# A change to a kernel

A Trainium2 kernel in Tile. Each change is traced through the code before it is run; then its result is given, and at the end why.

## The inputs

From the reference program:

~~~python
D_MODEL = 1024
BATCH = 1
SEQ = 512
DEPTH = 1
N_MIXERS = 2
RMS_EPS = 1e-6
DN_HEAD_DIM = 128
DN_HEADS = D_MODEL // DN_HEAD_DIM
DN_WIDTH = DN_HEADS * DN_HEAD_DIM
DN_CONV = 4
DN_CHUNK = 64
DN_IN = 4 * DN_WIDTH + 2 * DN_HEADS
SWA_HEAD_DIM = 64
SWA_HEADS = D_MODEL // SWA_HEAD_DIM
SWA_KV_HEADS = SWA_HEADS // 8
SWA_GROUP = SWA_HEADS // SWA_KV_HEADS
SWA_QKV = (SWA_HEADS + 2 * SWA_KV_HEADS) * SWA_HEAD_DIM
WINDOW = 128
SWA_BLOCK = WINDOW
NUM_BUCKETS = 32
MAX_DISTANCE = 128
D_FF = 4 * D_MODEL
N_DN_LAYERS = (DEPTH + N_MIXERS - 1) // N_MIXERS
N_SWA_LAYERS = DEPTH // N_MIXERS
NSA_HEADS = 8
NSA_KV_GROUPS = 2
NSA_HPG = NSA_HEADS // NSA_KV_GROUPS
NSA_HEAD_DIM = 64
NSA_WIDTH = NSA_HEADS * NSA_HEAD_DIM
NSA_KV_WIDTH = NSA_KV_GROUPS * NSA_HEAD_DIM
CMP_BLOCK = 32
CMP_STRIDE = 16
CMP_HIDDEN = 128
SLC_BLOCK = 64
SLC_TOPK = 16
WINDOW_2 = 512
N_BRANCH = 3
FORCED_SCORE = 1.0e4
MLA_HEADS = 8
MLA_NOPE_DIM = 64
MLA_ROPE_DIM = 32
MLA_V_DIM = 64
Q_BLOCK = 128
def setup_inputs(seed=0):
    out = dict(first_inputs(seed))
    for name, value in second_inputs(seed + 1).items():
        if name != "x":
            out[name + "_2"] = value
    return out
def setup_inputs(seed=0):
    import zlib
    import numpy as np
    out = dict(_drawn_inputs(seed))
    spreads = {}
    factors = {'norm_mix': 2.87,
     'norm_mlp': 3.322,
     'norm_final': 3.005,
     'dn_norm_w': 4.762,
     'ada_b_2': 8.0,
     'norm_g_2': 8.0,
     'cmp_pos_2': 8.0,
     'cmp_k_w1_2': 7.184,
     'cmp_k_w2_2': 6.742,
     'q_norm_g_2': 8.0,
     'w_q_up_2': 3.256,
     'kv_norm_g_2': 8.0,
     'final_norm_g_2': 2.818}
    for name, (base, spread) in spreads.items():
        noise = np.random.default_rng([zlib.crc32(name.encode()), seed]).standard_normal(out[name].shape)
        drawn = base * np.exp(spread * noise) if base else spread * noise
        out[name] = __import__('jax').numpy.asarray(drawn.astype(out[name].dtype))
    for name, factor in factors.items():
        out[name] = (out[name] * factor).astype(out[name].dtype)
    return out
~~~

## The kernel

This version passes the check below. Parts that the changes do not touch are left out, as marked.

~~~python
import numpy as np
import concourse.bass as bass
from concourse import mybir
F32 = mybir.dt.float32
F32R = mybir.dt.float32r
BF16 = mybir.dt.bfloat16
I32 = mybir.dt.int32
AF = mybir.ActivationFunctionType
OP = mybir.AluOpType
AX = mybir.AxisListType
PSUM = bass.MemoryType.PSUM
DRAM = bass.MemoryType.DRAM
P = 128
S = 512
D = 1024
NT = S // P
KO = D // P
H = 8
FF = 4096
EPS = 1e-6
BIG = 1e30
NB2 = 25
ND2 = 16
NL16 = 5
NRAW = 2
ALL = slice(0, S)
class K:
    def __init__(self, tc, A, ctx):
        self.tc, self.nc, self.A = tc, tc.nc, A
        self.n = 0
        e = ctx.enter_context
        self.cp = e(tc.tile_pool(name="cst", bufs=1))
        self.wp = e(tc.tile_pool(name="wgt", bufs=3))
        self.lp = e(tc.tile_pool(name="l16", bufs=NL16))
        self.bp = e(tc.tile_pool(name="big", bufs=NB2))
        self.pp = e(tc.tile_pool(name="ps", bufs=4, space=PSUM))
        self.dp = e(tc.tile_pool(name="drm", bufs=1, space=DRAM))
# ... lines 38 to 41 left out
    def nm(self, s):
        self.n += 1
        return f"{s}_{self.n}"
    def phase(self, ctx, s):
        self.cp = ctx.enter_context(self.tc.tile_pool(name="c" + s, bufs=1))
        self.sp = ctx.enter_context(self.tc.tile_pool(name="s" + s, bufs=2))
    def const(self, name, shape, dt=F32, src=None, eng=None):
        t = self.cp.tile(list(shape), dt, tag=name, name=name)
        if src is not None:
            (eng or self.nc.sync).dma_start(out=t, in_=src)
        return t
    def b(self, s, shape=(P, 512), dt=F32):
        return self.bp.tile(list(shape), dt, tag="b2", name=self.nm(s))
    def d(self, s, shape=(P, 512), dt=F32):
        return self.bp.tile(list(shape), dt, tag="d2", name=self.nm(s), bufs=ND2)
    def big(self, s, shape, dt=F32):
        return self.lp.tile(list(shape), dt, tag="l16", name=self.nm(s))
    def sm(self, s, shape, bufs=2, dt=F32):
        return self.sp.tile(list(shape), dt, tag=s, name=self.nm(s), bufs=bufs)
    def mm(self, s="mm"):
        return self.pp.tile([P, 512], F32, tag="mm", name=self.nm(s))
    def tp(self, s="tp"):
        return self.pp.tile([P, 512], F32, tag="tp", name=self.nm(s), bufs=2)
    def xp(self, s="xp"):
        return self.pp.tile([P, 512], F32, tag="xp", name=self.nm(s), bufs=2)
    def raw(self, s="wraw"):
        return self.wp.tile([P, 1024], F32, tag="wraw", name=self.nm(s), bufs=NRAW)
    def rows(self, src, eng=None):
        t = [self.b("row") for _ in range(2)]
        for i in range(2):
            (eng or self.nc.gpsimd).dma_start(out=t[i], in_=src[i * 512:(i + 1) * 512].partition_broadcast(P))
        return t
    def unit(self, src):
# ... lines 75 to 78 left out
        hi = self.wp.tile([P, 1024], F32R, tag="whi", name=self.nm("whi"))
        lo = self.wp.tile([P, 1024], F32R, tag="wlo", name=self.nm("wlo"))
        dst = raw[:, :n]
        if len(src.shape) == 3:
            dst = dst.rearrange("p (k n) -> p k n", k=src.shape[1])
        nc.sync.dma_start(out=dst, in_=src)
        nc.scalar.copy(hi[:, :n], raw[:, :n])
        nc.vector.tensor_sub(lo[:, :n], raw[:, :n], hi[:, :n])
        return hi, lo
    def mm3(self, ps, l, r, start, stop):
        nc = self.nc
        nc.tensor.matmul(ps, l[0], r[0], start=start, stop=False)
        nc.tensor.matmul(ps, l[0], r[1], start=False, stop=False)
        nc.tensor.matmul(ps, l[1], r[0], start=False, stop=stop)
    def fm(self, ps, u, hT, ts=ALL):
        for k in range(KO):
            w = slice(k * P, (k + 1) * P)
            self.mm3(ps[:, ts], (u[0][:, w], u[1][:, w]), (hT[0][:, k, ts], hT[1][:, k, ts]), k == 0, k == KO - 1)
    def rstd(self, ss, n, out=None):
        nc, w = self.nc, ss.shape[1]
        t = self.sm("rst", [P, 32], 4)[:, :w]
        nc.gpsimd.tensor_scalar(t, ss, 1.0 / n, EPS, OP.mult, OP.add)
        if out is None:
            out = self.sm("rst2", [P, 32], 4)[:, :w]
        nc.gpsimd.tensor_tensor(out, t, self.mhalf[:, :w], OP.pow)
        return out
    def sq(self, xh, out):
        self.nc.scalar.activation(self.b("sq"), xh, AF.Square, accum_out=out)
    def ss(self, xc):
        t = self.sm("ss", [P, 2], 6)
        for g in range(2):
            self.sq(xc[:, g * 512:(g + 1) * 512], t[:, g:g + 1])
        self.nc.gpsimd.tensor_tensor(t[:, 0:1], t[:, 0:1], t[:, 1:2], OP.add)
        return t[:, 0:1]
# ... lines 113 to 126 left out
def deltanet(g, xd):
# ... lines 128 to 140 left out
    def gated(t, ps):
        nc.scalar.activation(t, ps, AF.Tanh, scale=0.5)
        nc.vector.scalar_tensor_tensor(t, t, 1.0, ps, OP.add, OP.mult)
    def z0(c):
        ps = g.mm("z0")
        for k in range(KO):
            u, o = uz[k // 3], (k % 3) * 272
            l = tuple(t[:, k, c * P:(c + 1) * P] for t in hT)
            g.mm3(ps[:, :272], l, (u[0][:, o:o + 272], u[1][:, o:o + 272]), k == 0, k == KO - 1)
        nc.vector.tensor_copy(ba[:, :, c], ps[:, :2 * H])
        z[c][0] = g.b("z")
        gated(z[c][0][:, 0:256], ps[:, 16:272])
# ... lines 153 to 165 left out
    U = H * NT
    v3 = lambda t: t.rearrange("p (h c) -> p h c", h=H)
    p3 = lambda t: t.rearrange("p (c j) -> p c j", c=NT)
    hs = lambda t, h: t[:, h * NT:(h + 1) * NT]
    sm = lambda s: g.sm(s, [P, U], 1)
    av, bv = ba[:, H:, :], ba[:, :H, :]
    beta = sm("beta")
    y, t0, t1, t2 = sm("gy"), sm("g0"), sm("g1"), sm("g2")
# ... lines 174 to 198 left out
    gcd = g.dp.tile([U, P], F32, name="gcd")
# ... lines 200 to 211 left out
    def decays(h):
        X = g.b("X")
        dl[h], du[h] = g.d("dl"), g.d("du")
        nc.gpsimd.tensor_tensor(p3(X), p3(egr[:, h, :]), hs(gcs, h).unsqueeze(2).to_broadcast([P, NT, P]), OP.subtract)
        mb = lambda m: m[:, None, :].to_broadcast([P, NT, P])
        nc.vector.tensor_tensor(p3(dl[h]), p3(X), mb(maskS), OP.add)
        nc.gpsimd.tensor_tensor(p3(du[h]), p3(X), mb(maskU), OP.subtract)
        nc.scalar.activation(dl[h], dl[h], AF.Exp, scale=-1.0)
        nc.scalar.activation(du[h], du[h], AF.Exp)
        nc.scalar.activation(egr[:, h, :], egr[:, h, :], AF.Exp)
    def conv_silu(col, s):
        u = g.unit(A["w_qkv"][col])
        ps = g.mm(s)
        g.fm(ps, u, hT)
        cv, t = g.b(s), g.b("th")
        nc.scalar.activation(cv, ps, AF.Copy, scale=convw[:, col, 3:4])
        for d in range(1, 4):
            nc.vector.scalar_tensor_tensor(cv[:, d:], ps[:, :S - d], convw[:, col, 3 - d:4 - d], cv[:, d:], OP.mult, OP.add)
        nc.scalar.activation(t, cv, AF.Tanh)
        nc.vector.scalar_tensor_tensor(cv, t, 1.0, cv, OP.add, OP.mult)
        return cv
    def tok(src, s):
        pt = g.tp(s)
        for c in range(NT):
            nc.tensor.transpose(pt[:, c * P:(c + 1) * P], src[:, c * P:(c + 1) * P], g.ident)
        return pt
    def colsq(pt, out):
        for c in range(NT):
            junk = g.sm("csq", [P, P], 2)
            nc.scalar.activation(junk, pt[:, c * P:(c + 1) * P], AF.Square, accum_out=out[:, c:c + 1])
    ssk, ssq, rnk, rnq = sm("ssk"), sm("ssq"), sm("rnk"), sm("rnq")
    s_b, s_l, s_r = sm("s_b"), sm("s_l"), sm("s_r")
    kdec = g.big("kdec", [P, H, S])
    qT, kT = [None] * H, [None] * H
    ldr = g.dp.tile([NT, U, 32, 32], F32, name="ldr")
    def system(h):
        q, k = qT[h], kT[h]
        colsq(tok(q, "qt"), hs(ssq, h))
        pt = tok(k, "kt")
        colsq(pt, hs(ssk, h))
        nc.vector.tensor_tensor(p3(kdec[:, h, :]), p3(pt), hs(e_end, h).unsqueeze(2).to_broadcast([P, NT, P]), OP.mult)
        for ss, rn in ((ssk, rnk), (ssq, rnq)):
            nc.gpsimd.tensor_scalar(hs(ss, h), hs(ss, h), EPS, None, OP.add)
            nc.gpsimd.tensor_tensor(hs(rn, h), hs(ss, h), g.mhalf[:, :NT], OP.pow)
            if ss is ssk:
                nc.gpsimd.tensor_tensor(hs(s_b, h), hs(beta, h), hs(rnk, h), OP.mult)
                nc.gpsimd.tensor_tensor(hs(s_l, h), hs(s_b, h), hs(rnk, h), OP.mult)
        pg, pa = g.xp("G"), g.xp("A")
        for c in range(NT):
            cs = slice(c * P, (c + 1) * P)
# ... lines 262 to 270 left out
        for b in range(NT):
            bs = slice(32 * b, 32 * b + 32)
            nc.scalar.dma_start(out=ldr[b, h * NT:(h + 1) * NT].rearrange("u r c -> r u c"), in_=p3(dl[h])[bs, :, bs])
    for h in range(H + 1):
        if h < H:
            qT[h] = conv_silu(h, "q")
        if h == 0:
            decays(0)
        if h < H:
            kT[h] = conv_silu(8 + h, "k")
        if 0 < h < H:
            decays(h)
        if h > 0:
            system(h - 1)
    nc.vector.scalar_tensor_tensor(s_r, s_l, -1.0, e_gc, OP.mult, OP.mult)
    def zcols(n0, n1, i, o, ks):
        w = n1 - n0
        pz = [g.mm("z") for _ in range(NT)]
        for k in range(KO):
            if k % ks == 0:
                if k:
                    yield
                u = g.unit(A["w_z"][:, k:k + ks, n0:n1])
            uo = (k % ks) * w
            for c in range(NT):
                l = tuple(t[:, k, c * P:(c + 1) * P] for t in hT)
                g.mm3(pz[c][:, :w], l, (u[0][:, uo:uo + w], u[1][:, uo:uo + w]), k == 0, k == KO - 1)
        for c in range(NT):
            if i:
                z[c][1] = g.d("z")
            gated(z[c][i][:, o:o + w], pz[c][:, :w])
    for _ in zcols(0, 256, 0, 256, 4):
        pass
    scr = g.big("scr", [P, 4096])
    BL, X, T32, Ys = (scr[:, i * 1024:(i + 1) * 1024] for i in range(4))
    T64, Y2s = scr[0:64, 0:2048], scr[0:64, 2048:4096]
    TT = g.big("TT", [P, U, P])
    nc.gpsimd.memset(TT.rearrange("p u j -> p (u j)"), 0.0)
    nc.scalar.dma_start(out=BL, in_=ldr.rearrange("b u r c -> (b u) (r c)"))
    nc.gpsimd.memset(X, 0.0)
    nc.gpsimd.memset(X[:, 0:1024:33], 1.0)
    B3, X3 = (t.rearrange("p (r c) -> p r c", r=32) for t in (BL, X))
    zc = zcols(256, 768, 1, 0, 2)
    for j in range(31):
        if j in (2, 9, 16):
            next(zc)
        n, w = 31 - j, j + 1
        t3 = Ys[:, :n * w].rearrange("p (r c) -> p r c", r=n)
        nc.vector.tensor_tensor(t3, B3[:, j + 1:, j:j + 1].to_broadcast([P, n, w]), X3[:, j:j + 1, :w].to_broadcast([P, n, w]), OP.mult)
        nc.vector.tensor_tensor(X3[:, j + 1:, :w], X3[:, j + 1:, :w], t3, OP.subtract)
    xdr = g.dp.tile([NT, U, 32, 32], F32, name="xdr")
    nc.scalar.dma_start(out=xdr.rearrange("b u r c -> (b u) (r c)"), in_=X)
    T3, Y3 = (t.rearrange("p (u c) -> p u c", u=U) for t in (T32, Ys))
    for b in range(NT):
        nc.scalar.dma_start(out=T3[32 * b:32 * b + 32], in_=xdr[b].rearrange("u r c -> r u c"))
    for b in range(NT):
        bs = slice(32 * b, 32 * b + 32)
        nc.vector.transpose(TT[bs, :, bs], T3[bs])
    T64v, Y2v = (t.rearrange("p (u c) -> p u c", u=U) for t in (T64, Y2s))
    nc.gpsimd.memset(T64v[0:32, :, 32:64], 0.0)
    nc.gpsimd.tensor_copy(T64v[0:32, :, 0:32], T3[0:32])
    nc.gpsimd.tensor_copy(T64v[32:64, :, 32:64], T3[32:64])
    Lu = lambda u: dl[u // NT][:, (u % NT) * P:(u % NT + 1) * P]
    def merge32(u0, HB=16):
        us = slice(u0, u0 + HB)
        py = g.xp("Y")
        y3 = py.rearrange("p (u c) -> p u c", u=HB)
        for u in range(HB):
            for m in (0, 64):
                a, b = slice(m, m + 32), slice(m + 32, m + 64)
                nc.tensor.matmul(y3[a, u, :], Lu(u0 + u)[b, a], TT[b, u0 + u, b], start=True, stop=True)
        for m in (0, 64):
            nc.scalar.copy(Y3[m:m + 32, us, :], y3[m:m + 32])
        pc, p0 = g.xp("C"), g.xp("C0")
        c3, q3 = (t.rearrange("p (u c) -> p u c", u=HB) for t in (pc, p0))
        for u in range(HB):
            for m in (0, 64):
                a = slice(m, m + 32)
                nc.tensor.matmul(c3[a, u, :], T3[a, u0 + u, :], Y3[a, u0 + u, :], start=True, stop=True)
            nc.tensor.matmul(q3[32:64, u, :], Y3[0:32, u0 + u, :], T3[0:32, u0 + u, :], start=True, stop=True)
        for m in (0, 64):
            nc.scalar.mul(TT[m:m + 32, us, m + 32:m + 64], c3[m:m + 32], -1.0)
        nc.vector.tensor_scalar(T64v[32:64, us, 0:32], q3[32:64], -1.0, None, OP.mult)
    def merge64(u0, HB=8):
        us = slice(u0, u0 + HB)
        py = g.xp("Y2")
        y3 = py[0:64].rearrange("p (u c) -> p u c", u=HB)
        for u in range(HB):
            nc.tensor.matmul(y3[:, u, :], Lu(u0 + u)[64:128, 0:64], TT[64:128, u0 + u, 64:128], start=True, stop=True)
        nc.scalar.copy(Y2v[:, us, :], y3)
        pc = g.xp("C2")
        c3 = pc[0:64].rearrange("p (u c) -> p u c", u=HB)
        for u in range(HB):
            nc.tensor.matmul(c3[:, u, :], T64v[:, u0 + u, :], Y2v[:, u0 + u, :], start=True, stop=True)
        nc.vector.tensor_scalar(TT[0:64, us, 64:128], c3, -1.0, None, OP.mult)
    for u0 in (0, 16):
        merge32(u0)
    for u0 in range(0, U, 8):
        merge64(u0)
    for _ in zc:
        pass
    vb = g.big("vb", [P, H, S])
    og = [None, None]
    st = [g.d("S") for _ in range(2)]
    sv = lambda h: st[h // 4][:, (h % 4) * P:(h % 4 + 1) * P]
    o2 = {}
    R, V = {}, {}
    def scan_a(c, h):
        cs, u = slice(c * P, (c + 1) * P), h * NT + c
        if c == 0:
            R[c, h] = vb[:, h, cs]
            return
        if h % 4 == 0:
            R[c, -1 - h // 4] = g.d("R")
        r = R[c, h] = R[c, -1 - h // 4][:, (h % 4) * P:(h % 4 + 1) * P]
        pk = g.mm("kS")
        nc.tensor.matmul(pk[:, :P], kT[h][:, cs], sv(h), start=True, stop=True)
        nc.vector.scalar_tensor_tensor(r, pk[:, :P], s_r[:, u:u + 1], vb[:, h, cs], OP.mult, OP.add)
    def scan_b(c, h):
        u = h * NT + c
        if h % 4 == 0:
            V[c, -1 - h // 4] = g.d("V")
        v = V[c, h] = V[c, -1 - h // 4][:, (h % 4) * P:(h % 4 + 1) * P]
        pv = g.mm("V")
        nc.tensor.matmul(pv[:, :P], TT[:, u, :], R[c, h], start=True, stop=True)
        nc.scalar.copy(v, pv[:, :P])
    def scan_c(c, h):
        cs, u = slice(c * P, (c + 1) * P), h * NT + c
        if h == 0:
            o2[c] = [g.b("o") for _ in range(2)] + [g.sm("oss", [P, H], 2)]
        v = V[c, h]
        po = g.xp("o")
        if c:
            nc.tensor.matmul(po[:, :P], qT[h][:, cs], sv(h), start=True, stop=False)
        if c < NT - 1:
            pS = g.mm("dS")
            nc.tensor.matmul(pS[:, :P], kdec[:, h, cs], v, start=True, stop=True)
        nc.tensor.matmul(po[:, :P], du[h][:, cs], v, start=(c == 0), stop=True)
        if c == 0:
            nc.vector.tensor_copy(sv(h), pS[:, :P])
        elif c < NT - 1:
            nc.vector.scalar_tensor_tensor(sv(h), sv(h), e_last[:, u:u + 1], pS[:, :P], OP.mult, OP.add)
        o = o2[c][h // 4][:, (h % 4) * P:(h % 4 + 1) * P]
        nc.vector.tensor_copy(o, po[:, :P])
        junk = g.sm("csq", [P, P], 2)
        nc.scalar.activation(junk, po[:, :P], AF.Square, accum_out=o2[c][2][:, h:h + 1])
    def scan_out(c):
        cs = slice(c * P, (c + 1) * P)
        if og[0] is None:
            og[:] = [g.big(f"og{i}", [P, H, S], F32R) for i in range(2)]
        rq, ss = rnq[:, c::NT], o2[c][2]
        t, rs = g.sm("ot", [P, H], 2), g.sm("ors", [P, H], 2)
        nc.gpsimd.tensor_tensor(t, rq, rq, OP.mult)
        nc.gpsimd.tensor_tensor(t, t, ss, OP.mult)
        nc.gpsimd.tensor_scalar(t, t, 1.0 / (P * P), EPS, OP.mult, OP.add)
        nc.gpsimd.tensor_tensor(rs, t, g.mhalf[:, :H], OP.pow)
        nc.gpsimd.tensor_tensor(rs, rs, rq, OP.mult)
        nc.gpsimd.tensor_scalar(rs, rs, 0.5 * P ** -0.5, None, OP.mult)
        for i in range(2):
            pt = g.tp("oT")
            for j in range(4):
                h, js = 4 * i + j, slice(j * P, (j + 1) * P)
                nc.vector.scalar_tensor_tensor(o2[c][i][:, js], o2[c][i][:, js], rs[:, h:h + 1], z[c][i][:, js], OP.mult, OP.mult)
                nc.tensor.transpose(pt[:, js], o2[c][i][:, js], g.ident)
            hi, lo = (t_[:, 4 * i:4 * i + 4, cs] for t_ in og)
            pv = pt.rearrange("p (h t) -> p h t", h=4)
            nc.scalar.activation(hi, pv, AF.Copy, scale=normw[:, 0:1])
            nc.vector.scalar_tensor_tensor(lo, pv, normw[:, 0:1], hi, OP.mult, OP.subtract)
    seq = [(c, h) for c in range(NT) for h in range(H)]
    def scan_step(i):
        if i < len(seq):
            scan_a(*seq[i])
        if 0 <= i - 1 < len(seq):
            scan_b(*seq[i - 1])
        if 0 <= i - 2 < len(seq):
            c, h = seq[i - 2]
            scan_c(c, h)
            if h == H - 1:
                scan_out(c)
    vs = {}
    for h in range(H + 1):
        if h < H:
            vs[h] = conv_silu(16 + h, "v")
        if h:
            nc.vector.tensor_tensor(p3(vb[:, h - 1, :]), p3(tok(vs.pop(h - 1), "vt")), hs(s_b, h - 1).unsqueeze(2).to_broadcast([P, NT, P]), OP.mult)
            scan_step(h - 1)
    for i in range(H, len(seq) + 2):
        scan_step(i)
    x1 = g.big("x1", [P, NT, D])
    for c in range(NT):
        nc.sync.dma_start(out=x1[:, c, :], in_=xd[c * P:(c + 1) * P, :])
    return x1, lambda evac: tm_gemm(g, A["dn_w_out"], lambda k, c: tuple(t[:, k, c * P:(c + 1) * P] for t in og), KO, evac, tail=3)
def tm_gemm(g, w, lT, nk, evac, k0=0, tail=1):
    for n in range(2):
        ns = slice(n * 512, (n + 1) * 512)
        ps = [g.mm("tm") for _ in range(NT)]
        nu = nk // 2
        last = nu - (tail if n else 1)
        def part(c, i, u):
            for k in (2 * i, 2 * i + 1):
                uo = (k % 2) * 512
                g.mm3(ps[c], lT(k, c), (u[0][:, uo:uo + 512], u[1][:, uo:uo + 512]), k == 0, k == nk - 1)
# ... lines 473 to 477 left out
        for c in range(NT):
            for i, u in enumerate(us):
                part(c, last + i, u)
            evac(c, n, ns, ps[c])
def split(g, src, hi, lo, gain=None):
    nc = g.nc
    if gain is None:
        nc.scalar.copy(hi, src)
        nc.vector.tensor_sub(lo, src, hi)
    else:
        nc.scalar.activation(hi, src, AF.Copy, scale=gain)
        nc.vector.scalar_tensor_tensor(lo, src, gain, hi, OP.mult, OP.subtract)
def mlp(g, x, out_proj, final, fill):
    nc, A = g.nc, g.A
    gain = g.rows(A["norm_mlp"])
    hT = [None, None]
    st = {}
    def evac(c, n, ns, ps):
        nc.vector.tensor_tensor(x[:, c, ns], x[:, c, ns], ps, OP.add)
        if n == 0:
            st[c] = g.sm("ss", [P, 2], 6)
        g.sq(x[:, c, ns], st[c][:, n:n + 1])
        if n == 1:
            if c == 0:
                hT[:] = [g.big(f"hT{i}", [P, KO, S], F32R) for i in range(2)]
            t = st[c]
            nc.gpsimd.tensor_tensor(t[:, 0:1], t[:, 0:1], t[:, 1:2], OP.add)
            g.norm_T(x[:, c, :], g.rstd(t[:, 0:1], D), gain, hT, c)
    out_proj(evac)
    if 'd_x1' in A: nc.sync.dma_start(out=A['d_x1'].rearrange('(c p) d -> p c d', p=P), in_=x)
    NH = FF // P // 2
    for half in range(2):
        hid = []
        def up(f, ps):
            t = g.b("rl")
            nc.scalar.activation(t, ps, AF.Relu)
            nc.vector.tensor_tensor(t, t, t, OP.mult)
            hl = [g.d("hid", dt=F32R), g.b("hid", dt=F32R)]
            split(g, t, *hl)
            hid.append(hl)
            if fill:
                fill.pop(0)()
        f0 = 0
        if half == 0:
            f0 = 3
            us = [g.unit(A["w_up"][f]) for f in range(f0)]
            pss = [g.mm("up") for _ in range(f0)]
            for ts in (slice(0, 256), slice(256, 512)):
                for u, ps in zip(us, pss):
# ... lines 527 to 529 left out
        for f in range(f0, NH):
            u = g.unit(A["w_up"][half * NH + f])
            ps = g.mm("up")
            g.fm(ps, u, hT)
            up(f, ps)
        def evac2(c, n, ns, ps):
            nc.vector.tensor_tensor(x[:, c, ns], x[:, c, ns], ps, OP.add)
            if half:
                final(c, n, ns)
        tm_gemm(g, A["w_down"], lambda k, c: tuple(t[:, c * P:(c + 1) * P] for t in hid[k]), NH, evac2, half * NH, tail=3 if half else 1)
NSA_SC = 0.125
TWO_PI = 2.0 * np.pi
PI_C = [6.28125, 0.0019350051879882812, 3.0199159819880037e-07, 2.0667027991e-13]
MAGIC = 12582912.0
# ... lines 544 to 550 left out
    def start():
        t = g.rows(A["c"])
        for i in range(2):
            th = g.b("th")
            nc.scalar.activation(th, t[i], AF.Tanh, scale=0.5)
            nc.vector.scalar_tensor_tensor(t[i], th, 1.0, t[i], OP.add, OP.mult)
        crs.extend(t)
    part = g.const("modp", [P, 24, 2])
    def piece(i):
        w = g.raw("ada")
        nc.sync.dma_start(out=w, in_=A["ada_w"][i])
        for h in range(2):
            hs = slice(h * 512, (h + 1) * 512)
            nc.vector.scalar_tensor_tensor(w[:, hs], w[:, hs], 0.5, crs[h], OP.mult, OP.mult, accum_out=part[:, i, h:h + 1])
    def finish():
        nc.vector.tensor_tensor(mod, part[:, :, 0], part[:, :, 1], OP.add)
        nc.vector.tensor_tensor(mod, mod, adab, OP.add)
        nc.vector.scalar_tensor_tensor(gn, mod[:, 8:16], 1.0, gn, OP.add, OP.mult)
        rows["shift"], rows["gain"] = row(mod[:, 0:8]), row(gn)
    def row(col):
        out = []
        for h in range(2):
            pg = g.xp("row")
            for j in range(4):
                k = 4 * h + j
                nc.tensor.matmul(pg[:, j * P:(j + 1) * P], col[:, k:k + 1].to_broadcast([P, P]), g.ident, start=True, stop=True)
            t = g.b("row")
            nc.scalar.copy(t, pg)
            out.append(t)
        return out
# ... lines 581 to 584 left out
def rope_tables(g, fill):
# ... lines 586 to 588 left out
    rd = g.dp.tile([P, S], F32, name="rope_d")
# ... lines 590 to 606 left out
        p3 = pt.rearrange("p (c f) -> p c f", c=NT)
# ... lines 608 to 610 left out
    def table(kind):
        out = []
        for r0, w in (((0, 32), (64, 32)), ((32, 16), (96, 16)))[kind]:
            t = g.b("trig")
            for i in range(P // w):
                nc.gpsimd.dma_start(out=t[i * w:(i + 1) * w, :], in_=rd[r0:r0 + w, :])
            out.append(t)
        return out
    return table, tt
def rope(g, a, b, tab, o1, o2, tmp):
    nc = g.nc
    sin, cos = tab
    t1, t2 = tmp
    nc.vector.tensor_tensor(o1, a, cos, OP.mult)
    nc.vector.tensor_tensor(t1, b, sin, OP.mult)
    nc.gpsimd.tensor_tensor(o1, o1, t1, OP.subtract)
    nc.vector.tensor_tensor(o2, b, cos, OP.mult)
    nc.vector.tensor_tensor(t2, a, sin, OP.mult)
    nc.gpsimd.tensor_tensor(o2, o2, t2, OP.add)
def block2(g, x, out):
    nc, A = g.nc, g.A
    fill = []
    G = type("G", (), {})()
# ... lines 634 to 637 left out
    def masks():
        st = [g.b("bfs") for _ in range(2)]
        for i, w in ((0, 512), (1, 256)):
            nc.gpsimd.dma_start(out=st[i][:, :w], in_=A["msk2"][:, i * 512:i * 512 + w])
            nc.vector.tensor_copy(bfc.rearrange("p m j -> p (m j)")[:, i * 512:i * 512 + w], st[i][:, :w])
        G.nf = g.rows(A["norm_final"])
        G.tabN = table(0)
# ... lines 645 to 654 left out
    st = {}
    def final(c, n, ns):
# ... lines 657 to 665 left out
        if c == 0:
            hT.extend(g.big(f"hT{i}", [P, KO, S], F32R) for i in range(2))
        s2 = g.sm("ss2", [P, 2], 4)
        nc.gpsimd.tensor_tensor(s2, t[:, 0:3:2], t[:, 1:4:2], OP.add)
# ... lines 670 to 677 left out
    def rest():
        block2_rest(g, x, out, hT, G, table, tabT, gate_row, identb, caus, bfc, val0, ones, eighth, qng, kvg)
    return fill, final, rest
def block2_rest(g, x, out, hT, G, table, tabT, gate_row, identb, caus, bfc, val0, ones, eighth, qng, kvg):
# ... lines 682 to 685 left out
    ut = [g.unit(A["w_tm"][:, k0:k1, :]) for k0, k1 in ((0, 3), (3, 6), (6, 8))]
    vs, vw = (g.b(s, [P, NT, P]) for s in ("vs", "vw"))
    gl = g.const("gl", [P, NT, 24])
    kr = g.const("kr", [P, NT, 32])
    for c in range(NT):
        ps = g.mm("tm2")
        for k in range(KO):
            u, o = ut[k // 3], (k % 3) * 312
            l = tuple(t[:, k, c * P:(c + 1) * P] for t in hT)
            g.mm3(ps[:, :312], l, (u[0][:, o:o + 312], u[1][:, o:o + 312]), k == 0, k == KO - 1)
        nc.scalar.copy(vs[:, c, :], ps[:, 0:128])
        nc.scalar.copy(vw[:, c, :], ps[:, 128:256])
        nc.vector.tensor_copy(gl[:, c, :], ps[:, 256:280])
# ... lines 699 to 701 left out
    def proj(i, s):
        ps = g.mm(s)
        g.fm(ps, g.unit(A["w_fm"][i]), hT)
        return ps
    def roped(pa, pb, tab, sc=None):
        o, t = [g.b("ro") for _ in range(2)], [g.b("rt") for _ in range(2)]
        rope(g, pa, pb, tab, o[0], o[1], t)
        parts = []
        for v in o:
            hl = [g.b("rp", dt=F32R) for _ in range(2)]
            split(g, v, hl[0], hl[1], sc)
            parts.append(hl)
        return parts
    kst = g.big("kst", [P, 2, 4, S], F32R)
    qst = g.big("qst", [P, H, S], F32R)
    pk = proj(0, "k"), proj(1, "k")
    kp = roped(*pk, tabN)
    for i in range(2):
        kd = g.dp.tile([2, 4, 32, S], F32, name=f"kd{i}")
        for half in range(2):
            nc.scalar.dma_start(out=kd[half].rearrange("i p t -> (i p) t"), in_=kp[half][i].bitcast(F32))
        for r in range(4):
            nc.scalar.dma_start(out=kst[r * 32:r * 32 + 32, i].bitcast(F32), in_=kd[r % 2].rearrange("i p t -> p i t"))
    for gr in range(2):
        pq = proj(2 + 2 * gr, "q"), proj(3 + 2 * gr, "q")
        qp = roped(*pq, tabN, eighth[:, 0:1])
        qd = g.dp.tile([4, 4, 32, S], F32, name=f"qd{gr}")
# ... lines 729 to 732 left out
    kcst, vblk = compressed(g, proj, tabN, fill)
    pcT = [None, None]
    def cmp_soft(gr, c):
        cs = slice(c * P, (c + 1) * P)
        if c == 0:
            pcT[gr] = g.b("pcT")
        pc = pcT[gr]
        ps = g.mm("sc")
        nc.tensor.matmul(ps[:, :P], identb, bfc[:, 2 + c, :], start=True, stop=False, skip_group_check=True)
        for i in range(4):
            h = 4 * gr + i
            for part in range(2):
                nc.tensor.matmul(ps[:, 32 * i:32 * i + 32], qst[:, h, cs], kcst[:, part, gr, :], start=False, stop=(part == 1), skip_group_check=True)
        p3 = ps[:, :P].rearrange("p (h n) -> p h n", h=4)
        m, sm_ = g.sm("cm", [P, 4], 3), g.sm("cs", [P, 4], 3)
        e = g.sm("ce", [P, 4, 32], 3)
        nc.vector.tensor_reduce(m, p3, axis=AX.X, op=OP.max)
        nc.vector.tensor_tensor(e, p3, m.unsqueeze(2).to_broadcast([P, 4, 32]), OP.subtract)
        nc.scalar.activation(e, e, AF.Exp)
        nc.vector.tensor_reduce(sm_, e, axis=AX.X, op=OP.add)
        nc.vector.reciprocal(sm_, sm_)
        gv = gl[:, c, 12 * gr:12 * gr + 12:3]
        if c == 0:
            nc.vector.scalar_tensor_tensor(sm_, sm_, val0[:, 0:1], gv, OP.mult, OP.mult)
        else:
            nc.vector.tensor_tensor(sm_, sm_, gv, OP.mult)
        nc.gpsimd.tensor_tensor(e, e, sm_.unsqueeze(2).to_broadcast([P, 4, 32]), OP.mult)
        pt = g.tp("pcT")
        nc.tensor.transpose(pt[:, :P], e.rearrange("p h n -> p (h n)"), g.ident)
        nc.scalar.copy(pc[:, cs], pt[:, :P])
    mix = [None] * 8
    zs = {}
    def soft(ps, ext, scale, f):
        m = g.sm("mx", [P, 1], 8)
        nc.vector.tensor_reduce(m, ps[:, :ext], axis=AX.X, op=OP.max, negate=True)
        if scale is None:
            scale = 1.0
        else:
            nc.gpsimd.tensor_tensor(m, m, scale, OP.mult)
        p = g.b("p")
        nc.scalar.activation(p[:, :ext], ps[:, :ext], AF.Exp, bias=m, scale=scale, accum_out=f)
        return p
    def pv(ps, vt, c, fs, po, start):
        ext = (c + 1) * P
        pts = []
        for p, f in zip(ps, fs):
            nc.vector.tensor_scalar(p[:, :ext], p[:, :ext], f, None, OP.mult)
        for i, p in enumerate(ps):
            pt = g.tp("pT")
            for kb in range(c + 1):
                nc.tensor.transpose(pt[:, kb * P:(kb + 1) * P], p[:, kb * P:(kb + 1) * P], g.ident)
            t = g.b("pT")
            (nc.scalar.copy if i else nc.vector.tensor_copy)(t[:, :ext], pt[:, :ext])
            pts.append(t)
        for kb in range(c + 1):
            for i, t in enumerate(pts):
                nc.tensor.matmul(po[i], vt(kb, i), t[:, kb * P:(kb + 1) * P], start=start and kb == 0, stop=kb == c, skip_group_check=True)
    def gate_z(i):
        pz = proj(11 + i, "z")
        t = zs[i] = g.b("z2")
        nc.scalar.activation(t, pz, AF.Tanh, scale=0.5)
        nc.vector.scalar_tensor_tensor(t, t, 1.0, pz, OP.add, OP.mult)
    def finish(po, i):
        z = zs.pop(i)
        nc.vector.scalar_tensor_tensor(z, po, 0.5, z, OP.mult, OP.mult)
        if 'd_mix' in A: nc.sync.dma_start(out=A['d_mix'][i], in_=z)
        mix[i] = [g.d("mix", dt=F32R) for _ in range(2)]
        split(g, z, *mix[i])
    acc, keep = {}, {}
    def nsa_s(pr, c):
        gr, ext, cs = pr // 2, (c + 1) * P, slice(c * P, (c + 1) * P)
        f4 = g.sm("f4", [P, 4], 3)
        pl = []
        for i in range(4):
            h, br = 2 * pr + i // 2, i % 2
            ps = g.mm("s")
            for part in range(2):
                nc.tensor.matmul(ps[:, :ext], qst[:, h, cs], kst[:, part, 2 * br + gr, :ext], start=(part == 0), stop=False, skip_group_check=True)
# ... lines 811 to 817 left out
    def nsa_o(pr, c):
        gr, cs = pr // 2, slice(c * P, (c + 1) * P)
        if c == 0:
            acc[pr] = g.xp("oN")
            nc.tensor.matmul(acc[pr], bfc[:, 2 + NT, :], bfc[:, 0:4, :].rearrange("p m j -> p (m j)"), start=True, stop=False, skip_group_check=True)
        po = acc[pr]
        pl, f4 = keep.pop((pr, c))
        for br in range(2):
            vt = (vs, vw)[br]
            pv([pl[br], pl[2 + br]], lambda kb, i: vt[:, kb, gr * 64:gr * 64 + 64], c, [f4[:, 2 * i + br:2 * i + br + 1] for i in range(2)],
               [po[i * 64:i * 64 + 64, cs] for i in range(2)], False)
        if c == NT - 1:
            nc.tensor.matmul(po, vblk[:, gr, pr % 2, :], pcT[gr], start=False, stop=True, skip_group_check=True)
            finish(po, pr)
    for gr in range(2):
        for c in range(NT):
            fill.append(lambda gr=gr, c=c: cmp_soft(gr, c))
        fill.append(lambda gr=gr: gate_z(2 * gr))
        fill.append(lambda gr=gr: gate_z(2 * gr + 1))
    M = mla(g, proj, roped, kr, table, tabT, qng, kvg, ones, soft, pv, finish, identb, caus, fill, gate_z)
    nsa = [(pr, c) for pr in range(4) for c in range(NT)]
    units = [(nsa_s, nsa_o, u) for u in nsa] + [(M.s, M.o, (p, c)) for p in range(4) for c in range(NT)]
    fill_at = spread(fill, len(units), M)
    j = 0
    for i in range(len(units) + 1):
        if i < len(units):
            units[i][0](*units[i][2])
        lim = fill_at[i] if i < len(fill_at) else len(fill)
        while j < lim:
            fill[j]()
# ... lines 848 to 853 left out
    def evac(c, n, ns, ps):
# ... lines 855 to 861 left out
        if n:
            nc.gpsimd.tensor_tensor(t[:, 0:1], t[:, 0:1], t[:, 1:2], OP.add)
            r = g.rstd(t[:, 0:1], D)
            for h in range(2):
                hs = slice(h * 512, h * 512 + 512)
                nc.vector.scalar_tensor_tensor(x[:, c, hs], x[:, c, hs], r, gfin[h], OP.mult, OP.mult)
                nc.sync.dma_start(out=out[c * P:(c + 1) * P, hs], in_=x[:, c, hs])
    tm_gemm(g, A["w_out_2"], lambda k, c: tuple(t[:, c * P:(c + 1) * P] for t in mix[k]), 8, evac, tail=3)
def spread(fill, n, M):
    need = {2: M.n_cmp0, 6: M.n_cmp0 + 2, 10: M.n_cmp1, 14: M.n_cmp1 + 2}
    need.update(M.need)
    out, lo = [], 0
    pts = sorted(need.items())
    for i in range(n):
        nxt = next(((u, v) for u, v in pts if u >= i), (n - 1, len(fill)))
        u, v = nxt
        v = max(v, lo)
        lo = lo + -(-(v - lo) // (u - i + 1))
        out.append(lo)
    return out
def compressed(g, proj, tabN, fill):
# ... lines 883 to 888 left out
    def one(j):
        pk = proj(6 + j, "kc")
        kd = g.b("kcd", [P, 2, 256])
        nc.scalar.copy(kd, pk.rearrange("p (i s) -> p s i", s=2))
        k2 = g.raw("kc2")[:, :768].rearrange("p (g i) -> p g i", g=3)
        nc.gpsimd.memset(k2[:, 2, :], 0.0)
        nc.gpsimd.tensor_copy(k2[:, 2, 0:16], cpos)
        for s in range(2):
            for gr in range(2):
                nc.scalar.dma_start(out=k2[64 * s:64 * s + 64, gr, :], in_=kd[64 * gr:64 * gr + 64, s, :])
        ph = g.mm("hid")
        for l in range(16):
            if l % 8 == 0:
                w1 = g.raw("w1")
                nc.sync.dma_start(out=w1, in_=A["cmp_w1"][j][:, l * P:(l + 8) * P])
            nc.tensor.matmul(ph[:, :93], w1[:, (l % 8) * P:(l % 8 + 1) * P], k2[:, :, l:l + 241:8], start=(l == 0), stop=(l == 15))
        bias = g.sm("hb", [P, 1], 2)
        nc.vector.tensor_copy(bias, ph[:, 62:63])
        hid, th = g.sm("hid", [P, 62], 2), g.sm("hth", [P, 62], 2)
        nc.vector.tensor_scalar(hid, ph[:, :62], bias, 0.5, OP.add, OP.mult)
        nc.scalar.activation(th, hid, AF.Tanh)
        nc.vector.scalar_tensor_tensor(hid, th, 1.0, hid, OP.add, OP.mult)
        po = g.mm("cmpo")
        if j == 0:
            for i in range(2):
                nc.tensor.matmul(po[0:32, 64 * i:64 * i + 62], w2[:, 0, 32 * i:32 * i + 32], hid, start=True, stop=True)
            v = lambda i: po[0:32, 64 * i:64 * i + 62].rearrange("p (g n) -> p g n", g=2)
            o = [g.sm("ko", [32, 2, 32], 2) for _ in range(2)]
            t = [g.sm("kt", [32, 2, 31], 2) for _ in range(2)]
            tab = tuple(tb[0:32, 31:512:16][:, None, :].to_broadcast([32, 2, 31]) for tb in tabN)
            for i in range(2):
                nc.vector.memset(o[i], 0.0)
            rope(g, v(0), v(1), tab, o[0][:, :, 0:31], o[1][:, :, 0:31], t)
            for i in range(2):
                hl = [g.sm("kp", [32, 2, 32], 4, F32R) for _ in range(2)]
                split(g, o[i], hl[0], hl[1])
                for part in range(2):
                    for d in range(2):
                        r = 64 * d + 32 * i
                        nc.scalar.dma_start(out=kcst[r:r + 32, part].bitcast(F32), in_=hl[part].bitcast(F32))
        else:
            for gr in range(2):
                for i in range(4):
                    nc.tensor.matmul(po[32 * i:32 * i + 31, 64 * gr:64 * gr + 64], hid[:, 31 * gr:31 * gr + 31], w2[:, 1, :], start=True, stop=True)
                for i in range(4):
                    nc.scalar.copy(vblk[32 * i:32 * i + 31, gr, i // 2, (i % 2) * 64:(i % 2) * 64 + 64], po[32 * i:32 * i + 31, 64 * gr:64 * gr + 64])
    fill.append(lambda: one(0))
    fill.append(lambda: one(1))
    return kcst, vblk
def mla(g, proj, roped, kr, table, tabT, qng, kvg, ones, soft, pv, finish, identb, caus, fill, gate_z):
    nc, A = g.nc, g.A
    M = type("M", (), {})()
# ... lines 941 to 943 left out
    def latent_q(i):
        ps = proj(8 + i, "cq")
        sq[i] = g.b("cqs")
        nc.scalar.activation(sq[i], ps, AF.Square)
        cq[i] = [g.b("cq", dt=F32R) for _ in range(2)]
        split(g, ps, cq[i][0], cq[i][1], qng[:, i:i + 1])
        if i == 0:
            return
        pr = g.tp("ssq")
        for c in range(NT):
            for j in range(2):
# ... lines 955 to 959 left out
    def latent_kv():
        ps = proj(10, "ckv")
        s_, raw = g.b("cqs"), g.b("ckr")
        nc.scalar.activation(s_, ps, AF.Square)
        nc.scalar.activation(raw, ps, AF.Copy, scale=kvg[:, 0:1])
        pr = g.tp("ssk")
        for c in range(NT):
            nc.tensor.matmul(pr[:, c:c + 1], s_[:, c * P:(c + 1) * P], ones, start=True, stop=True)
        ssk = g.sm("mss", [P, NT], 2)
        nc.vector.tensor_copy(ssk, pr[:, 0:NT])
        rk = g.rstd(ssk, 128)
        pr = g.tp("rkb")
        for c in range(NT):
            nc.tensor.matmul(pr[:, c * P:(c + 1) * P], rk[:, c:c + 1].to_broadcast([P, P]), g.ident, start=True, stop=True)
        nc.vector.tensor_tensor(raw, raw, pr, OP.mult)
        ck.extend(g.b("ckv", dt=F32R) for _ in range(2))
        split(g, raw, ck[0], ck[1])
    def rope_key():
        o = g.b("kro", [P, NT, 4, 32])
        t1, t2 = (g.sm("krt", [P, NT, 16], 2) for _ in range(2))
        k1, k2 = kr[:, :, 0:16], kr[:, :, 16:32]
        sn, cn = tabT[:, 0], tabT[:, 1]
        for dst, a, b, op in ((0, k1, k2, OP.subtract), (16, k2, k1, OP.add)):
            nc.vector.tensor_tensor(t1, a, cn, OP.mult)
            nc.vector.tensor_tensor(t2, b, sn, OP.mult)
            nc.vector.tensor_tensor(o[:, :, 0, dst:dst + 16], t1, t2, op)
        hi = g.sm("krh", [P, NT, 32], 1, F32R)
        nc.vector.tensor_copy(hi, o[:, :, 0, :])
        nc.vector.tensor_sub(o[:, :, 2, :], o[:, :, 0, :], hi)
        nc.vector.tensor_copy(o[:, :, 3, :], o[:, :, 2, :])
        nc.vector.tensor_copy(o[:, :, 0, :], hi.bitcast(F32))
        nc.vector.tensor_copy(o[:, :, 1, :], hi.bitcast(F32))
        pt = g.tp("krT")
        for c in range(NT):
            nc.tensor.transpose(pt[:, c * P:(c + 1) * P], o[:, c].rearrange("p r f -> p (r f)"), g.ident)
        T["krs"] = g.b("krs", dt=F32R)
        nc.scalar.copy(T["krs"], pt)
    def q_rope():
        T["tab"] = table(1)
        T["wq"] = []
        for i in range(2):
            u = g.unit(A["w_q_up"][:, i, 0:256])
            T["wq"].append(u)
        pp = []
        for j in range(2):
            ps = g.mm("qup")
            for k in range(2):
                u = T["wq"][k]
                g.mm3(ps, (u[0][:, j * P:(j + 1) * P], u[1][:, j * P:(j + 1) * P]), cq[k], k == 0, k == 1)
            pp.append(ps)
        T["qrs"] = qrs = g.big("qrs", [P, H, S], F32R)
        qp = roped(*pp, T["tab"])
        qd = g.dp.tile([2, 2, H, 16, S], F32, name="qrd")
        for i in range(2):
            for half in range(2):
                nc.scalar.dma_start(out=qd[i, half].rearrange("h p t -> (h p) t"), in_=qp[half][i].bitcast(F32))
                for rep in range(2):
                    r = 64 * rep + 32 * i + 16 * half
                    nc.scalar.dma_start(out=qrs[r:r + 16].bitcast(F32), in_=qd[i, half].rearrange("h p t -> p h t"))
    def values():
        uk = g.unit(A["w_kv_up"][:, 512:])
        T["vm"] = [g.b("vm") for _ in range(NT)]
        for c in range(NT):
            ps = g.mm("vm")
            g.mm3(ps, tuple(t[:, c * P:(c + 1) * P] for t in ck), (uk[0][:, :512], uk[1][:, :512]), True, True)
            nc.scalar.copy(T["vm"][c], ps)
    def prep(p):
        uq = g.unit(A["w_q_up"][:, :, 256 + p * P:384 + p * P])
        ps = g.mm("qup")
        for k in range(2):
            g.mm3(ps, (uq[0][:, k * P:(k + 1) * P], uq[1][:, k * P:(k + 1) * P]), cq[k], k == 0, k == 1)
        hl = [g.b("qn", dt=F32R) for _ in range(2)]
        split(g, ps, hl[0], hl[1])
        uk = g.unit(A["w_kv_up"][:, p * P:(p + 1) * P])
        ps = g.mm("kn")
        g.mm3(ps, (uk[0][:, :P], uk[1][:, :P]), ck, True, True)
        kl = [g.b("kn", dt=F32R) for _ in range(2)]
        split(g, ps, kl[0], kl[1])
        T["st", p] = pst = g.big("pst", [P, 6, S], F32R)
        for hh in range(2):
            hs = slice(64 * hh, 64 * hh + 64)
            for d in range(2):
                ds = slice(64 * d, 64 * d + 64)
                for i, src in enumerate((hl[d], kl[0], kl[1])):
                    nc.scalar.dma_start(out=pst[ds, 3 * hh + i, :].bitcast(F32), in_=src[hs].bitcast(F32))
    keep, acc = {}, {}
    def s(p, c):
        ext, cs = (c + 1) * P, slice(c * P, (c + 1) * P)
        f2 = g.sm("f2", [P, 2], 3)
        pst, qrs, krs = T["st", p], T["qrs"], T["krs"]
        pl = []
        for hh in range(2):
            ps = g.mm("s")
            q, k1, k2 = (pst[:, 3 * hh + i, :] for i in range(3))
            nc.tensor.matmul(ps[:, :ext], q[:, cs], k1[:, :ext], start=True, stop=False, skip_group_check=True)
# ... lines 1055 to 1060 left out
    def o(p, c):
        cs = slice(c * P, (c + 1) * P)
        if c == 0:
            acc[p] = g.xp("oM")
        po, (pl, f2) = acc[p], keep.pop((p, c))
        vm = T["vm"]
        pv(pl, lambda kb, i: vm[kb][:, (2 * p + i) * 64:(2 * p + i) * 64 + 64], c, [f2[:, i:i + 1] for i in range(2)],
           [po[i * 64:i * 64 + 64, cs] for i in range(2)], True)
        if c == NT - 1:
            finish(po, 4 + p)
# ... lines 1071 to 1080 left out
def fm_pack(w):
    k, n = w.shape
    return np.ascontiguousarray(w.reshape(k // P, P, n // P, P).transpose(2, 1, 0, 3)).reshape(n // P, P, k)
def tm_pack(w):
    k, n = w.shape
    return np.ascontiguousarray(w.reshape(k // P, P, n).transpose(1, 0, 2))
def col_pack(v):
    return np.ascontiguousarray(v.reshape(-1, P).T)
def pack(I):
    I = {k: np.asarray(v) for k, v in I.items()}
# ... lines 1091 to 1128 left out
    q, kc, vc, ks, vs, kw, vw, gl, zn, cq, ckv, kr, zm = (w[:, off[m]:off[m + 1]] for m in range(13))
# ... lines 1130 to 1146 left out
def body(tc, A):
    from contextlib import ExitStack
    with ExitStack() as ctx:
        g = K(tc, A, ctx)
        with ExitStack() as c1:
            g.phase(c1, "1")
            x, out_proj = deltanet(g, A["x"])
        with ExitStack() as c2:
            g.phase(c2, "2")
            fill, final, rest = block2(g, x, A["out"])
            mlp(g, x, out_proj, final, fill)
            rest()
def kernel(**inputs):
# ... lines 1160 to 1164 left out
    for name, a in pack(inputs).items():
        arrays[f"in_{name}_dram"] = a
        A[name] = nc.dram_tensor(f"in_{name}_dram", a.shape, mybir.dt.from_np(a.dtype), kind="ExternalInput").ap()
    A["out"] = nc.dram_tensor("out_0_dram", (S, D), F32, kind="ExternalOutput").ap()
# ... lines 1169 to 1173 left out
~~~

## The check

Each version is built for the chip and then run in the instruction-level simulator with its race detector on. The run must end, and the outputs must be finite and agree with the reference within bounds. A version can fail by a data race, a semaphore race, a deadlock, NaN or inf, wrong values, a read of memory that it has not written, or a refusal by the build. The simulator fills memory that was never written with NaN and refuses most reads of bytes that still belong to an earlier tile. Tile gives a tile its slot at its first write; tiles of one tag take their slots in the order in which the code first writes them, while other ready work may be reordered; a deadlock over slots is found when the kernel is built. The race detector takes semaphore waits and drains, with what follows from them, as order. Queue order serves between TensorE's matmuls and transposes, except in the row-tile case below; on another engine it does not order a compute instruction's write after an earlier compute instruction's read, whatever the distance. It also counts as data races, when nothing orders them, two engines on one PSUM bank and 32-partition quadrant, reads included; two matmuls from different row tiles of one tiling mode into one bank and quadrant; and two Pool instructions in which different Q7 cores both read or both write the same 16 partitions, the cores being counted from each operand's start partition. A wait on an engine's compute instruction covers its earlier compute instructions. Most reads of SBUF or PSUM bytes last written under another tensor's name are refused, padding included.

## Change 1, to the kernel above

~~~diff
--- before.py
+++ after.py
@@ -19,7 +19,7 @@
 FF = 4096
 EPS = 1e-6
 BIG = 1e30
-NB2 = 25
+NB2 = 28
 ND2 = 16
 NL16 = 5
 NRAW = 2
@@ -286,6 +286,9 @@
     def zcols(n0, n1, i, o, ks):
         w = n1 - n0
         pz = [g.mm("z") for _ in range(NT)]
+        if i:
+            for c in range(NT):
+                z[c][1] = g.d("z")
         for k in range(KO):
             if k % ks == 0:
                 if k:
@@ -296,8 +299,6 @@
                 l = tuple(t[:, k, c * P:(c + 1) * P] for t in hT)
                 g.mm3(pz[c][:, :w], l, (u[0][:, uo:uo + w], u[1][:, uo:uo + w]), k == 0, k == KO - 1)
         for c in range(NT):
-            if i:
-                z[c][1] = g.d("z")
             gated(z[c][i][:, o:o + w], pz[c][:, :w])
     for _ in zcols(0, 256, 0, 256, 4):
         pass
@@ -310,10 +311,17 @@
     nc.gpsimd.memset(X, 0.0)
     nc.gpsimd.memset(X[:, 0:1024:33], 1.0)
     B3, X3 = (t.rearrange("p (r c) -> p r c", r=32) for t in (BL, X))
-    zc = zcols(256, 768, 1, 0, 2)
+    vb, vs = [None] * H, {}
+    def values(h):
+        if h < H:
+            vs[h] = conv_silu(16 + h, "v")
+        if h:
+            vb[h - 1] = g.b("vb")
+            nc.vector.tensor_tensor(p3(vb[h - 1]), p3(tok(vs.pop(h - 1), "vt")), hs(s_b, h - 1).unsqueeze(2).to_broadcast([P, NT, P]), OP.mult)
+    NV = 6
     for j in range(31):
-        if j in (2, 9, 16):
-            next(zc)
+        if j % 5 == 1 and j // 5 < NV:
+            values(j // 5)
         n, w = 31 - j, j + 1
         t3 = Ys[:, :n * w].rearrange("p (r c) -> p r c", r=n)
         nc.vector.tensor_tensor(t3, B3[:, j + 1:, j:j + 1].to_broadcast([P, n, w]), X3[:, j:j + 1, :w].to_broadcast([P, n, w]), OP.mult)
@@ -367,43 +375,35 @@
         merge32(u0)
     for u0 in range(0, U, 8):
         merge64(u0)
-    for _ in zc:
-        pass
-    vb = g.big("vb", [P, H, S])
     og = [None, None]
-    st = [g.d("S") for _ in range(2)]
-    sv = lambda h: st[h // 4][:, (h % 4) * P:(h % 4 + 1) * P]
-    o2 = {}
-    R, V = {}, {}
+    sc = g.big("sc", [P, H, S])
+    sv = lambda h: sc[:, h // 4, (h % 4) * P:(h % 4 + 1) * P]
+    o2, R, V = {}, {}, {}
     def scan_a(c, h):
         cs, u = slice(c * P, (c + 1) * P), h * NT + c
         if c == 0:
-            R[c, h] = vb[:, h, cs]
+            R[c, h] = vb[h][:, cs]
             return
-        if h % 4 == 0:
-            R[c, -1 - h // 4] = g.d("R")
-        r = R[c, h] = R[c, -1 - h // 4][:, (h % 4) * P:(h % 4 + 1) * P]
+        r = R[c, h] = sc[:, 2 + h // 4, (h % 4) * P:(h % 4 + 1) * P]
         pk = g.mm("kS")
         nc.tensor.matmul(pk[:, :P], kT[h][:, cs], sv(h), start=True, stop=True)
-        nc.vector.scalar_tensor_tensor(r, pk[:, :P], s_r[:, u:u + 1], vb[:, h, cs], OP.mult, OP.add)
+        nc.vector.scalar_tensor_tensor(r, pk[:, :P], s_r[:, u:u + 1], vb[h][:, cs], OP.mult, OP.add)
     def scan_b(c, h):
         u = h * NT + c
-        if h % 4 == 0:
-            V[c, -1 - h // 4] = g.d("V")
-        v = V[c, h] = V[c, -1 - h // 4][:, (h % 4) * P:(h % 4 + 1) * P]
-        pv = g.mm("V")
+        v = V[c, h] = sc[:, 4 + h // 4, (h % 4) * P:(h % 4 + 1) * P]
+        pv = g.mm("V") if c else g.tp("V")
         nc.tensor.matmul(pv[:, :P], TT[:, u, :], R[c, h], start=True, stop=True)
         nc.scalar.copy(v, pv[:, :P])
     def scan_c(c, h):
         cs, u = slice(c * P, (c + 1) * P), h * NT + c
         if h == 0:
-            o2[c] = [g.b("o") for _ in range(2)] + [g.sm("oss", [P, H], 2)]
+            o2[c] = [sc[:, 6 + i, :] if c % 2 else g.d("o") for i in range(2)] + [g.sm("oss", [P, H], 2)]
         v = V[c, h]
         po = g.xp("o")
         if c:
             nc.tensor.matmul(po[:, :P], qT[h][:, cs], sv(h), start=True, stop=False)
         if c < NT - 1:
-            pS = g.mm("dS")
+            pS = g.mm("dS") if c else g.xp("dS")
             nc.tensor.matmul(pS[:, :P], kdec[:, h, cs], v, start=True, stop=True)
         nc.tensor.matmul(po[:, :P], du[h][:, cs], v, start=(c == 0), stop=True)
         if c == 0:
@@ -447,14 +447,15 @@
             scan_c(c, h)
             if h == H - 1:
                 scan_out(c)
-    vs = {}
-    for h in range(H + 1):
-        if h < H:
-            vs[h] = conv_silu(16 + h, "v")
-        if h:
-            nc.vector.tensor_tensor(p3(vb[:, h - 1, :]), p3(tok(vs.pop(h - 1), "vt")), hs(s_b, h - 1).unsqueeze(2).to_broadcast([P, NT, P]), OP.mult)
-            scan_step(h - 1)
-    for i in range(H, len(seq) + 2):
+    for h in range(NV, H + 1):
+        values(h)
+    zc = zcols(256, 768, 1, 0, 2)
+    for i in range(len(seq) + 2):
+        if i in (0, 2, 4):
+            next(zc)
+        if i == 6:
+            for _ in zc:
+                pass
         scan_step(i)
     x1 = g.big("x1", [P, NT, D])
     for c in range(NT):
@@ -745,7 +746,7 @@
                 nc.tensor.matmul(ps[:, 32 * i:32 * i + 32], qst[:, h, cs], kcst[:, part, gr, :], start=False, stop=(part == 1), skip_group_check=True)
         p3 = ps[:, :P].rearrange("p (h n) -> p h n", h=4)
         m, sm_ = g.sm("cm", [P, 4], 3), g.sm("cs", [P, 4], 3)
-        e = g.sm("ce", [P, 4, 32], 3)
+        e = g.b("ce", [P, 4, 32])
         nc.vector.tensor_reduce(m, p3, axis=AX.X, op=OP.max)
         nc.vector.tensor_tensor(e, p3, m.unsqueeze(2).to_broadcast([P, 4, 32]), OP.subtract)
         nc.scalar.activation(e, e, AF.Exp)
@@ -904,7 +905,8 @@
             nc.tensor.matmul(ph[:, :93], w1[:, (l % 8) * P:(l % 8 + 1) * P], k2[:, :, l:l + 241:8], start=(l == 0), stop=(l == 15))
         bias = g.sm("hb", [P, 1], 2)
         nc.vector.tensor_copy(bias, ph[:, 62:63])
-        hid, th = g.sm("hid", [P, 62], 2), g.sm("hth", [P, 62], 2)
+        ht = g.b("hid")
+        hid, th = ht[:, 0:62], ht[:, 64:126]
         nc.vector.tensor_scalar(hid, ph[:, :62], bias, 0.5, OP.add, OP.mult)
         nc.scalar.activation(th, hid, AF.Tanh)
         nc.vector.scalar_tensor_tensor(hid, th, 1.0, hid, OP.add, OP.mult)
@@ -913,14 +915,16 @@
             for i in range(2):
                 nc.tensor.matmul(po[0:32, 64 * i:64 * i + 62], w2[:, 0, 32 * i:32 * i + 32], hid, start=True, stop=True)
             v = lambda i: po[0:32, 64 * i:64 * i + 62].rearrange("p (g n) -> p g n", g=2)
-            o = [g.sm("ko", [32, 2, 32], 2) for _ in range(2)]
-            t = [g.sm("kt", [32, 2, 31], 2) for _ in range(2)]
+            kw = g.b("ko")
+            o = [kw[0:32, i * 64:i * 64 + 64].rearrange("p (g n) -> p g n", g=2) for i in range(2)]
+            t = [kw[0:32, 128 + i * 64:190 + i * 64].rearrange("p (g n) -> p g n", g=2) for i in range(2)]
+            kr_ = g.b("kp", dt=F32R)
             tab = tuple(tb[0:32, 31:512:16][:, None, :].to_broadcast([32, 2, 31]) for tb in tabN)
             for i in range(2):
                 nc.vector.memset(o[i], 0.0)
             rope(g, v(0), v(1), tab, o[0][:, :, 0:31], o[1][:, :, 0:31], t)
             for i in range(2):
-                hl = [g.sm("kp", [32, 2, 32], 4, F32R) for _ in range(2)]
+                hl = [kr_[0:32, (2 * i + m) * 64:(2 * i + m) * 64 + 64].rearrange("p (g n) -> p g n", g=2) for m in range(2)]
                 split(g, o[i], hl[0], hl[1])
                 for part in range(2):
                     for d in range(2):
@@ -976,14 +980,15 @@
         split(g, raw, ck[0], ck[1])
     def rope_key():
         o = g.b("kro", [P, NT, 4, 32])
-        t1, t2 = (g.sm("krt", [P, NT, 16], 2) for _ in range(2))
+        kt = g.b("krt")
+        t1, t2 = (kt[:, i * 64:i * 64 + 64].rearrange("p (c f) -> p c f", c=NT) for i in range(2))
         k1, k2 = kr[:, :, 0:16], kr[:, :, 16:32]
         sn, cn = tabT[:, 0], tabT[:, 1]
         for dst, a, b, op in ((0, k1, k2, OP.subtract), (16, k2, k1, OP.add)):
             nc.vector.tensor_tensor(t1, a, cn, OP.mult)
             nc.vector.tensor_tensor(t2, b, sn, OP.mult)
             nc.vector.tensor_tensor(o[:, :, 0, dst:dst + 16], t1, t2, op)
-        hi = g.sm("krh", [P, NT, 32], 1, F32R)
+        hi = g.b("krh", [P, NT, 32], F32R)
         nc.vector.tensor_copy(hi, o[:, :, 0, :])
         nc.vector.tensor_sub(o[:, :, 2, :], o[:, :, 0, :], hi)
         nc.vector.tensor_copy(o[:, :, 3, :], o[:, :, 2, :])
~~~

### Trace

1. The diff, in order.
   - `NB2 = 25` to `28`: tag `b2` grows by three 2 KiB slots per partition.
   - `zcols`: `z[c][1] = g.d("z")` moves to the generator's start (tag `d2`).
   - Inversion loop: `next(zc)` becomes `values(j // 5)`; `vb` turns from one `l16` tile into eight `b2` tiles.
   - Scan: `st`, `R`, `V` and odd-`c` `o` become slices of `sc` (`l16`); even-`c` `o` goes to `d2`. At `c == 0`, `V` moves to PSUM tag `tp` and `dS` to `xp`.
   - Tail: `values(6..8)`, then `zcols(256, 768, 1, 0, 2)` interleaved with scan steps 0 to 6.
   - Phase 2: `ce`, `hid`/`hth`, `ko`/`kt`, `kp`, `krt`, `krh` move from `sm` tags to `b2`.

2. Trips of `values`. `j % 5 == 1 and j // 5 < 6` holds at j = 1, 6, 11, 16, 21, 26, giving `values(0)` to `values(5)`; `range(NV, H + 1)` gives 6, 7, 8. `values(0)` only convolves, `values(8)` only writes `vb[7]`. So `vb[0..7]` are each written once, all before `scan_step(0)`. `s_b` is filled by `system(0..7)`, and hT is still live. Indexing `vb[h][:, cs]` has the old shape [128, 128].

3. Do 28 `b2` slots suffice in phase 1? Live through the scan: 8 `qT`, 8 `kT`, 4 `z[c][0]`, making 20. At `values(5)`: 20 + `vb[0..3]` + `vs[4]` + `cv` + `th` = 27. At `values(6)`: 20 + 5 + `vs[5]` + `cv` + `th` = 28. At `values(7)`: 20 + 6 + `vs[6]` + `cv` = 28, and `th` would be the 29th.

4. Is `th` at `values(7)` a deadlock? `vs[6]` is read only by the four transposes in `tok(vs.pop(6), "vt")`. Those come later in the code but need a `tp` slot, not a `b2` slot. The earlier `tp` tile is freed by `vb[5]`, whose slot precedes. The transposes are therefore ready work and may be taken ahead; afterwards `vs[6]` is released and `th` gets its slot. `th` dies at the end of the convolution, and `vb[6]` takes its place: 20 + 7 + `vs[7]` = 28. In `values(8)` `vs[7]` is transposed and released, then `vb[7]` is written: 28 exactly. No cycle exists among these.

5. Does anything else ask for `b2` before `vb` dies? `scan_a`, `scan_b`, `scan_c` and `scan_out` contain no `g.b`; `zcols` with `i=1` calls `gated` in place on a `d2` tile. The next `b2` writers come after the scan, when q, k and `vb` are released. A persistent `b2` tile in the omitted lines of `deltanet` would break the exact fit. The old code held 20 + two `o` + previous `vs` + `cv` + `th` = 25 of 25, which leaves little place for one, though it could have used the same transpose relief.

6. `d2`, 16 slots. `du` holds 8 to the end; `dl` releases 8 after `merge32`/`merge64`, its last readers through `Lu`. New users: four `z[c][1]`, two `o` for c=0, two for c=2: 8 + 4 + 4 = 16 even without release. The first writes go o[0] at step 2, then z ×4 at step 6, then o[1]; none waits on a later one. Moving the `tile()` call takes no slot by itself.

7. `l16`, 5 slots. `sc` is first written in `scan_b(0,0)` by `nc.scalar.copy(v, pv)`; it takes the place `vb` took, once `scr` is released after the merges, which do not need `sc`. `og` is first written in `scan_out(0)` at step 9 and needs the hT slots. The last hT reader is now `zcols`, exhausted at `i == 6`. `x1` follows when `kdec` is free. That order is acyclic.

8. PSUM, tag `mm`, 4 slots. `pz` takes all four from step 0 to step 6. Do scan steps 0 to 6 need `mm`? They reach `scan_a(0,0..6)` (returns early), `scan_b(0,0..5)` (`g.tp("V")`), `scan_c(0,0..4)` (`g.xp("o")`, `g.xp("dS")`). None does. The first `kS` is in step 8, after `gated` has emptied `pz`. The three `next` calls cover k = 0–1, 2–3, 4–5 and the drain k = 6–7, so all eight k accumulate with `start` at 0 and `stop` at 7.

9. `xp`, 2 slots at c=0: first writes are `dS`, then `o`, per head. `dS` frees on `tensor_copy(sv(h))`, `o` on its copy and its Square. The next head waits on those only. `tp` at step 9 serves both `V` and `oT`; each is evacuated at once. Separate tiles have separate banks, so another tile's start flag cannot clear the bits of `pz`, as the Trainium skill's PSUM page gives the zero region as one bank.

10. `sc` contents. Rows 0–1 state, 2–3 R, 4–5 V, 6–7 odd `o`. State is written at c=0 before reads at c=1. R is written at step (c,h), read one step later and overwritten eight steps on. V is read in `scan_c` one step after its writing. Odd `o`: c=1 finishes in `scan_out(1)` at step 17; c=3 first writes at step 26. All regions are written before read, and the overwrites are same-tile WARs which dependency tracking covers. `rs` and `z[0][1]` exist by step 9.

11. Phase 2 shapes. `kw[0:32, 128+i*64:190+i*64]` is 62 wide, so [32,2,31], as `kt` was. `o[i]` uses columns 0–63 and 64–127, memset first. `kr_` quarters are 64 wide each, F32R, written by `split` before the DMAs. `ht` columns 0–61 and 64–125 are disjoint. `krt` halves are [128,4,16]. All operands are SBUF, start at partition 0 and are legal for their engines; the Pool operations keep one start partition.

12. Phase 2 `b2` demand. `cmp_soft` gains one (`ce`). `one(0)` had `kcd`; `hid`, `ko`, `kp` follow, with `kcd` released by its DMAs and `hid` by the `cmpo` matmuls. `rope_key` had `kro` and `krs`; `krt` and `krh` die before `krs` matters. No point requires more than three extra slots over the old 25, so the growth covers them even where the old pool was full.

13. Space. Named pools: 28×2 + 16×2 + 5×16 + wgt 32 = 200 KiB of about 208. Phase 2 gains 6144 B and drops ce 1536, hid and hth 1024, ko and kt 1024, kp 1024, krt 512, krh 512 = 5632 B, a net of +512 B. Phase 1 gains the whole 6144 B. The constants are partly left out (`__init__`, `block2`), so the total cannot be formed. The phase 1 items, among them twelve 128 B statistics, `csq`, `rst` and convw, are estimated at roughly 7 KiB, under the remaining 8.

14. Weighing. No certain fault was found. The tightest points are the exact 28-slot fit with `th` at `values(7)`, closed by the transposes of `vs[6]` needing no `b2` slot, and the unseen space total. The riskiest new access is the shared `sc` tile, closed by write-before-read in step 10. The forecast is a pass, with a slot deadlock or a space refusal as the residual risks.

Verdict before the run: it passes the check (chance of passing: 75 in 100).

### Result

The version passed the check.

## Why change 1 passed

A near version deadlocked:

~~~text
DeadlockException: Deadlock detected!
Tile ot_539_2895 (needed by I-2897, InstTensorTensor from kernel.py::422) is waiting for a slot of tag 'ot' of pool 's1' (bufs=2); all of that tag's slots are held by ot_447_2591, ot_492_2742.
[cut]
~~~

From that version to this one (the hunks that bear on the fault; 2 others are left out):

~~~diff
--- before.py
+++ after.py
@@ -391,5 +392,5 @@
         u = h * NT + c
         v = V[c, h] = sc[:, 4 + h // 4, (h % 4) * P:(h % 4 + 1) * P]
-        pv = g.mm("V")
+        pv = g.mm("V") if c else g.tp("V")
         nc.tensor.matmul(pv[:, :P], TT[:, u, :], R[c, h], start=True, stop=True)
         nc.scalar.copy(v, pv[:, :P])
@@ -403,5 +404,5 @@
             nc.tensor.matmul(po[:, :P], qT[h][:, cs], sv(h), start=True, stop=False)
         if c < NT - 1:
-            pS = g.mm("dS")
+            pS = g.mm("dS") if c else g.xp("dS")
             nc.tensor.matmul(pS[:, :P], kdec[:, h, cs], v, start=True, stop=True)
         nc.tensor.matmul(po[:, :P], du[h][:, cs], v, start=(c == 0), stop=True)
~~~

The easiest place to break is `mm`, four slots. `zcols(256, 768, 1, 0, 2)` takes all four as `pz` at i = 0 and returns them only when `gated` runs at i = 6, while scan steps 1 to 5 run between. The rule given with the check is that tiles of one tag are first written in code order.

With `pv = g.mm("V")`, the first V needs `pz` freed. That needs `gated`, which first-writes `z[c][1]` in `d2`. Code order puts the even `o` tile (step 2) earlier in `d2`, and `o` needs `po`, which needs V. The cycle closes.

`pv = g.mm("V") if c else g.tp("V")` cuts it, and `g.xp("dS")` keeps the other c = 0 product off `mm`. The first `kS` comes at step 8, after the drain.

The message names only `ot`. Its first write, `rq*rq`, needs no scan result, so two slots fill early and the third waits: likely a symptom of the stalled scan, not its origin. Moving the `g.d("z")` call is inert by the first-write rule.

Before the change, V and dS also used `mm`; `for _ in zc: pass` ahead of the scan had freed `pz`.

On a chip. No chip run of this version is shown, and a pass in the simulator leaves that open.

The trace in hindsight. The forecast was right. Step 8 decided it: `pz` fills `mm` through step 6, and steps 0 to 6 take nothing from it. Step 6 supplied the `d2` order, o[0] before z. The two were not joined into the cycle, and step 14 ranked other points tightest.

Step 9 is false at "`tp` at step 9 serves both `V` and `oT`": `scan_b` there handles (1,0), so V is in `mm`; the last V in `tp` is at step 8.

Step 5 is false at "= 25 of 25": the old `o[1]` was first written at scan step 6, after the last `conv_silu` in code order, so that code's order asks for 20 + `o[0]` + previous `vs` + `cv` + `th` = 24.

Step 11 is too wide at "All operands are SBUF": `rope` reads `v(0)` and `v(1)`, and the first write of `hid` reads `ph`, all in PSUM. Those reads are VectorE's; the Pool operands are in SBUF.

Steps 12 and 13 rest on left-out lines and an estimate ("roughly 7 KiB"); so does step 5's doubt over persistent `b2` tiles. The pass settles that 28 slots and the space suffice in the build.

To carry over. When a generator that holds every slot of a PSUM tag is interleaved with other work, check that this work takes nothing from that tag before the generator drains. Follow the drain's own first writes through the code order of their tag as well.
